# A change to a kernel

A Trainium2 kernel in Tile for eight cores. Each change is traced through the code before it is run; then its result is given, and at the end why.

## The inputs

From the reference program:

~~~python
D_MODEL = 2048
BATCH = 1
SEQ = 256
DEPTH = 2
GRID_W = 64
MLA_HEADS = 8
Q_LORA = 512
KV_LORA = 512
QK_NOPE = 128
QK_ROPE = 64
V_HEAD = 128
ROPE_THETA = 10000.0
Q_BLOCK = 128
NA_HEADS = 8
NA_HEAD_DIM = 128
NA_KH = 8
NA_KW = 16
D_FF = 4 * D_MODEL
EPS = 1e-6
MLA_W = MLA_HEADS * V_HEAD
NA_W = NA_HEADS * NA_HEAD_DIM
IN_WIDTHS = (Q_LORA, KV_LORA, QK_ROPE, NA_W, NA_W, NA_W, D_MODEL, D_MODEL)
IN_SPLITS = tuple(int(v) for v in np.cumsum(IN_WIDTHS)[:-1])
IN_TOTAL = int(sum(IN_WIDTHS))
kernel_name = "hybrid_mla_natten_sqrelu_encoder"
_drawn_inputs = setup_float32
def setup_float32(seed: int = 0) -> dict:
    key = jax.random.key(0)
    ks = jax.random.split(key, 16)
    f32 = jnp.float32
    def w(k, shape, fan_in):
        return jax.random.normal(k, shape, f32) * fan_in ** -0.5
    def gain(k, shape):
        return 1.0 + 0.01 * jax.random.normal(k, shape, f32)
    return {
        "x": jax.random.normal(ks[0], (BATCH, SEQ, D_MODEL), f32),
        "norm_mix": gain(ks[1], (DEPTH, D_MODEL)),
        "w_in": w(ks[2], (DEPTH, D_MODEL, IN_TOTAL), D_MODEL),
        "norm_qa": gain(ks[3], (DEPTH, Q_LORA)),
        "w_uq": w(ks[4], (DEPTH, Q_LORA, MLA_HEADS * (QK_NOPE + QK_ROPE)), Q_LORA),
        "norm_kva": gain(ks[5], (DEPTH, KV_LORA)),
        "w_ukv": w(ks[6], (DEPTH, KV_LORA, MLA_HEADS * (QK_NOPE + V_HEAD)), KV_LORA),
        "rpb": 0.02 * jax.random.normal(ks[7], (DEPTH, NA_HEADS, 2 * NA_KH - 1, 2 * NA_KW - 1), f32),
        "w_o_mla": w(ks[8], (DEPTH, MLA_W, D_MODEL), MLA_W),
        "w_o_na": w(ks[9], (DEPTH, NA_W, D_MODEL), NA_W),
        "w_out": w(ks[10], (DEPTH, D_MODEL, D_MODEL), D_MODEL),
        "norm_mlp": gain(ks[11], (DEPTH, D_MODEL)),
        "w_ff1": w(ks[12], (DEPTH, D_MODEL, D_FF), D_MODEL),
        "w_ff2": w(ks[13], (DEPTH, D_FF, D_MODEL), D_FF),
        "norm_final": gain(ks[14], (D_MODEL,)),
    }
def setup_float32(seed=0):
    import zlib
    import numpy as np
    out = dict(_drawn_inputs(seed))
    spreads = {}
    factors = {'norm_mix': 8.0,
     'norm_qa': 8.0,
     'norm_kva': 8.0,
     'rpb': 8.0,
     'norm_mlp': 4.886,
     'norm_final': 5.589}
    for name, (base, spread) in spreads.items():
        noise = np.random.default_rng([zlib.crc32(name.encode()), seed]).standard_normal(out[name].shape)
        drawn = base * np.exp(spread * noise) if base else spread * noise
        out[name] = __import__('jax').numpy.asarray(drawn.astype(out[name].dtype))
    for name, factor in factors.items():
        out[name] = (out[name] * factor).astype(out[name].dtype)
    return out
def setup_inputs():
    return {k: jnp.asarray(v).astype(jnp.bfloat16) for k, v in setup_float32(0).items()}
~~~

## The kernel

This version passes the check below. Parts that the changes do not touch are left out, as marked.

~~~python
import numpy as np
import concourse.bass as bass
from concourse import mybir
BF = mybir.dt.bfloat16
HF = mybir.dt.float16
FP = mybir.dt.float32
ALU = mybir.AluOpType
AF = mybir.ActivationFunctionType
AX = mybir.AxisListType
SYNC = (mybir.DependencyClass.Sync, mybir.DependencyReason.SCHED_ONLY)
ALL = ("core_a", "core_b", "hbm")
GROUPS = [list(range(8))]
EPS = 1e-6
D = 2048
S = 256
DEPTH = 2
CHAIN = 4
def input_shard_spec():
    return {
        "w_uq": (None, None, ALL),
        "w_ukv": (None, None, ALL),
        "rpb": (None, ALL, None, None),
        "w_o_mla": (None, None, ALL),
        "w_o_na": (None, None, ALL),
        "w_out": (None, None, ALL),
        "w_ff1": (None, None, ALL),
        "w_ff2": (None, ALL, None),
    }
# ... lines 29 to 36 left out
    cs = np.clip(c - 8, 0, 48)
# ... lines 38 to 46 left out
def kernel(tc, ins, outs):
    nc = tc.nc
    out = outs[0]
    with (
        tc.sbuf_pool(name="const", bufs=1) as cst,
        tc.sbuf_pool(name="wts", bufs=1) as wp,
        tc.sbuf_pool(name="act", bufs=1) as ap,
        tc.sbuf_pool(name="tmp", bufs=1) as tp,
        tc.psum_pool(name="acc", bufs=5) as pa,
        tc.psum_pool(name="sml", bufs=3) as pb,
    ):
        _body(nc, tc, ins, out, cst, wp, ap, tp, pa, pb)
def _body(nc, tc, ins, out, cst, wp, ap, tp, pa, pb):
    def acc(shape=(128, 512), dt=FP):
        return pa.tile(list(shape), dt, name="acc", tag="acc")
    def sml(shape=(128, 512), dt=FP):
        return pb.tile(list(shape), dt, name="sml", tag="sml")
    def tmp(shape, dt, name, bufs=1):
        return tp.tile(list(shape), dt, name=name, tag=name, bufs=bufs)
    E = mybir.EngineType
    region = tc.manual_schedule(engines={E.PE, E.DVE, E.Activation, E.SP})
    region.__enter__()
    mm = nc.tensor.matmul
    xn = ap.tile([128, 2, D], BF, name="xn", tag="me")
# ... lines 71 to 77 left out
    ctab = cst.tile([128, 704], FP, name="ctab")
    nc.scalar.dma_start(out=ctab[:, 448:704], in_=tabs[:, 448:704])
    growa = cst.tile([32, 128], BF, name="growa")
    growb = cst.tile([48, 128], BF, name="growb")
# ... lines 82 to 89 left out
    idf = ctab[:, 448:576]
    idh = cst.tile([128, 128], HF, name="idh")
    idb = cst.tile([128, 128], BF, name="idb")
    jb = cst.tile([128, 128], BF, name="jb")
    onesf = cst.tile([128, 128], FP, name="onesf")
    nc.vector.memset(onesf[:], 1.0)
    mh = cst.tile([128, 4], FP, name="mh")
# ... lines 97 to 99 left out
    W = [{} for _ in range(DEPTH)]
    chain = []
    depth = [CHAIN]
    hold = [None]
    def wdma(dst, src):
        i = nc.sync.dma_start(out=dst, in_=src)
        if len(chain) >= depth[0]:
            tc.add_manual_dep(i.ins, chain[-depth[0]].ins.name, mybir.DependencyInfo(*SYNC), reason="weight stream")
        if hold[0] is not None:
            tc.add_manual_dep(i.ins, hold[0], mybir.DependencyInfo(*SYNC), reason="behind the exchanges")
            hold[0] = None
        chain.append(i)
    wcols = {"c": (0, 128), "q": (1088, 128), "k": (2112, 128), "v": (3136, 128), "ga": (4160, 256), "gb": (6208, 256)}
    def load_in(l, names):
        win = ins["w_in"][l].rearrange("(k p) n -> p k n", p=128)
        for nm in names:
            base, n = wcols[nm]
            wide = 136 if nm == "v" else n
            t = wp.tile([128, 16, wide], BF, name="wi_" + nm, tag="wi_" + nm)
            pieces = 4
            for i in range(pieces):
                ks = slice(i * 16 // pieces, (i + 1) * 16 // pieces)
                wdma(t[:, ks, 0:n], win[:, ks, bass.ds(pid * n + base, n)])
            if nm == "v":
                wdma(t[:, :, 128:136], win[:, :, bass.ds(pid * 8 + 1024, 8)])
            W[l][nm] = t
    def load_up(l):
        w = W[l]
        uq = wp.tile([128, 4, 256], BF, name="uq", tag="uq")
        s = ins["w_uq"][l].rearrange("(k p) n -> p k n", p=128)
        wdma(uq[:, :, 0:192], s)
        wdma(uq[:, :, 192:256], s[:, :, 128:192])
        w["uq"] = uq
        w["ukv"] = wp.tile([128, 4, 256], BF, name="ukv", tag="ukv")
        wdma(w["ukv"][:], ins["w_ukv"][l].rearrange("(k p) n -> p k n", p=128))
    def load_o(l):
        w = W[l]
        to = wp.tile([128, 16, 256], BF, name="ff", tag="ff", bufs=8)
        w["w_o_na"], w["w_o_mla"] = to[:, 0:8], to[:, 8:16]
        w["w_out"] = wp.tile([128, 16, 256], BF, name="ff", tag="ff", bufs=8)
        for nm, k in (("w_o_na", 8), ("w_o_mla", 8), ("w_out", 16)):
            s = ins[nm][l].rearrange("(k p) n -> p k n", p=128)
            for i in range(k // 4):
                wdma(w[nm][:, 4 * i:4 * i + 4], s[:, 4 * i:4 * i + 4])
    def load_ff1(l, q):
        s = ins["w_ff1"][l].rearrange("(k p) n -> p k n", p=128)
        t = wp.tile([128, 16, 256], BF, name="ff", tag="ff", bufs=8)
        for i in range(4):
            wdma(t[:, 4 * i:4 * i + 4], s[:, 4 * i:4 * i + 4, q * 256:(q + 1) * 256])
        W[l].setdefault("ff1", []).append(t)
    def load_ff2(l, q):
        s = ins["w_ff2"][l].rearrange("(j p) n -> p j n", p=128)
        t = wp.tile([128, 8, 512], BF, name="ff", tag="ff", bufs=8)
        for i in range(4):
            wdma(t[:, 2 * i:2 * i + 2], s[:, 2 * i:2 * i + 2, q * 512:(q + 1) * 512])
        W[l].setdefault("ff2", []).append(t)
# ... lines 156 to 160 left out
    skew = nc.dram_tensor("rpb_pad", [30 * 127], BF)
# ... lines 162 to 164 left out
    bias_l = [cst.tile([128, 2, 4, 64], BF, name=f"bias{l}") for l in range(DEPTH)]
    def load_bias(l):
        for qy in range(4):
            base = (l * 15 + 7 - qy) * 127
            v = skew[base:base + 4 * 127]
            src = bass.AP(tensor=v.tensor, offset=v.offset, ap=[[1, 64], [127, 4], [1, 64]])
            nc.sync.dma_start(out=bias_l[l][64 * (qy % 2):64 * (qy % 2) + 64, qy // 2], in_=src)
# ... lines 172 to 182 left out
    gain = cst.tile([128, 80], FP, name="gain")
    def gain_T(rows, n, o):
        p = sml((128, 1024), BF)
        nc.tensor.transpose(p[:, 0:n], rows[:], idb[0:n, 0:n])
        nc.vector.tensor_copy(out=gain[:, o:o + n], in_=p[:, 0:n])
    gmix = lambda l, c: own[:, 2 * l + c:2 * l + c + 1]
    gmlp = lambda l, c: own[:, 4 + 2 * l + c:5 + 2 * l + c]
    gc = lambda l: own[:, 8 + l:9 + l]
    def rsqrt_mean(dst, src, n, fac=None):
        nc.vector.tensor_scalar(out=dst, in0=src, scalar1=1.0 / n if fac is None else fac, scalar2=EPS, op0=ALU.mult, op1=ALU.add)
        nc.gpsimd.tensor_tensor(out=dst, in0=dst, in1=mh[:, 0:dst.free_size()], op=ALU.pow)
    def bcast_mm(nat, dst):
        p = sml()
        mm(p[:, 0:128], nat.broadcast_to([128, 128]), idf, start=True, stop=True)
        nc.scalar.copy(out=dst, in_=p[:, 0:128])
    def sumsq_T(src, n, dst):
        sq = tmp([128, 256], FP, "sq", bufs=2)
        nc.scalar.activation(out=sq[:, 0:n * 128], in_=src, func=AF.Square)
        def fin():
            p = sml()
            for i in range(n):
                mm(p[:, 0:1], sq[:, i * 128:(i + 1) * 128], onesf[:, 0:1], start=(i == 0), stop=(i == n - 1))
            nc.vector.tensor_copy(out=dst, in_=p[:, 0:1])
        return fin
    def send(cc, dst, src, sem):
        inc = cc.remote_dma_broadcast_einops(dst, src, remote_sem=cc.sems[sem], repeat="R p f -> S p R f")
        cc.wait_inc(cc.sems[sem], inc, acquire=[dst])
    def total(dst, src):
        nc.vector.tensor_reduce(out=dst, in_=src.rearrange("p r o -> p (r o)"), axis=AX.X, op=ALU.add)
    ue = ap.tile([128, 2, 8, 2, 128], HF, name="ue", tag="ue")
    uk = lambda h: ue[:, h].rearrange("p r c t -> p (r c) t")
    xs = ap.tile([128, 2, D], HF, name="xs", tag="xe")
    rn = [tmp([128, 1], FP, f"rn{t}") for t in range(2)]
    def sq_part(t):
        ss = tmp([128, 2], FP, f"ss{t}")
        junk = ap.tile([128, D], HF, name="junk", tag="ce")
        CS = 1152
        nc.scalar.activation(out=junk[:, 0:CS], in_=xn[:, t, 0:CS], func=AF.Square, accum_out=ss[:, 0:1])
        nc.vector.scalar_tensor_tensor(out=junk[:, CS:D], in0=xn[:, t, CS:D], scalar=1.0, in1=xn[:, t, CS:D],
                                       op0=ALU.mult, op1=ALU.mult, accum_out=ss[:, 1:2])
        return ss
    def rs_part(t, ss):
        nc.vector.tensor_tensor(out=rn[t][:], in0=ss[:, 0:1], in1=ss[:, 1:2], op=ALU.add)
        rsqrt_mean(rn[t][:], rn[t][:], D)
    def xs_part(t):
        for b in range(2):
            nc.vector.tensor_scalar(out=xs[:, t, b * 1024:(b + 1) * 1024], in0=xn[:, t, b * 1024:(b + 1) * 1024],
                                    scalar1=rn[t][:], scalar2=None, op0=ALU.mult)
    def t_part(t, b):
        p = acc((128, 8, 128), HF)
        for k in range(8):
            nc.tensor.transpose(p[:, k], xs[:, t, (8 * b + k) * 128:(8 * b + k + 1) * 128], idh[:])
        nd = 8 if b == 0 else 2
        nc.vector.tensor_tensor(out=uk(t)[:, 8 * b:8 * b + nd], in0=p[:, 0:nd],
                                in1=gain[:, 8 * b:8 * b + nd].unsqueeze(2).broadcast_to([128, nd, 128]), op=ALU.mult)
        for k in range(8 * b + nd, 8 * b + 8):
            nc.scalar.activation(out=uk(t)[:, k], in_=p[:, k - 8 * b], func=AF.Copy, scale=gain[:, k:k + 1])
    s0 = sq_part(0)
    rs_part(0, s0)
# ... lines 242 to 251 left out
    xown = ap.tile([128, 2, 256], BF, name="xown", tag="xnat")
    nc.gpsimd.tensor_copy(out=xown[:], in_=xn[:, :, bass.ds(gpid * 256, 256)])
    own = cst.tile([128, 10], FP, name="own")
    for l in range(DEPTH):
        nc.vector.tensor_copy(out=own[:, 2 * l:2 * l + 2], in_=gain[:, bass.ds(vpid * 2 + 16 * l, 2)])
        nc.vector.tensor_copy(out=own[:, 4 + 2 * l:6 + 2 * l], in_=gain[:, bass.ds(vpid * 2 + (32 + 16 * l), 2)])
        nc.vector.tensor_copy(out=own[:, 8 + l:9 + l], in_=gain[:, bass.ds(vpid + (64 + 8 * l), 1)])
    nc.vector.tensor_copy(out=jb[:], in_=ctab[:, 576:704])
    xT = ap.tile([128, 2, 2, 128], FP, name="xT", tag="xT")
    rin = [None, None]
    rinv = [None, None]
    rb = [None, None]
    rbn = tmp([128, 2], FP, "rbn")
    rbv = tmp([128, 2], FP, "rbv")
    H = (0, 1)
    def mix_tiles():
        return ap.tile([128, 2, 8, 128], HF, name="ce", tag="ce"), ap.tile([128, 2, 8, 9], FP, name="c2e", tag="c2e")
    for l in range(DEPTH):
        w = W[l]
        last = l == DEPTH - 1
        def proj(p, wt, o, h):
            u = uk(h)
            for k in range(16):
                mm(p, wt[:, k, o:o + 128], u[:, k], start=(k == 0), stop=(k == 15))
        qa = tmp([128, 2, 128], HF, "na0")
        ka = tmp([128, 2, 128], HF, "na1")
        vn = tmp([128, 2, 128], HF, "vn")
        c2 = [tmp([128, 9], FP, f"c2{h}") for h in H]
        kpe = tmp([128, 2, 128], HF, "kpe")
        th = [[tmp([128, 2, 128], HF, f"th{g}{h}") for h in H] for g in "ab"]
        if l == 0:
            ce, c2e = mix_tiles()
            block = tc.collective(replica_groups=GROUPS, shared_outs=[ce[:], c2e[:]], sems=4)
            cc = block.__enter__()
        def lat(h, cc):
            ps = acc()
            proj(ps[:, 0:128], w["c"], 0, h)
            cp = tmp([128, 128], HF, f"cp{h}")
            nc.vector.tensor_scalar(out=cp[:], in0=ps[:, 0:128], scalar1=gc(l), scalar2=None, op0=ALU.mult)
            send(cc, ce[:, h], cp[:], 2 * h)
            return sumsq_T(ps[:, 0:128], 1, c2[h][:, 0:1])
        held = {}
        def na_qk(nm, h, first=None):
            if first is not False:
                ps = acc()
                proj(ps[:, 0:128], w[nm], 0, h)
                held[nm, h] = ps
            if first is True:
                return
            ps = held.pop((nm, h))
            d, sc = (qa, 128 ** -0.5) if nm == "q" else (ka, 1.0)
            if rb[h] is None:
                nc.scalar.mul(d[:, h], ps[:, 0:128], sc)
            else:
                nc.vector.scalar_tensor_tensor(out=d[:, h], in0=ps[:, 0:128], scalar=sc, in1=rb[h], op0=ALU.mult, op1=ALU.mult)
        def na_v(h):
            ps = acc()
            u = uk(h)
            for k in range(16):
                mm(ps[:, 0:136], u[:, k], w["v"][:, k], start=(k == 0), stop=(k == 15))
            sc = rbn[:, h:h + 1]
            nc.scalar.activation(out=c2[h][:, 1:9], in_=ps[:, 128:136], func=AF.Copy, scale=sc)
            nc.scalar.activation(out=vn[:, h], in_=ps[:, 0:128], func=AF.Copy, scale=sc)
            send(cc, c2e[:, h], c2[h][:], 2 * h + 1)
        def k_rope():
            kd = tmp([128, 2, 4, 32], HF, "kd")
            r1 = tmp([128, 2, 64], FP, "r1")
            r2 = tmp([128, 2, 64], FP, "r2")
            four = lambda x: x.rearrange("p h (r i) -> p h r i", i=8)
            for dst, o in ((r1, 0), (r2, 32)):
                for a in range(2):
                    nc.vector.tensor_tensor(out=four(dst[:, :, 32 * a:32 * a + 32]), in0=c2e[:, :, 4 * a:4 * a + 4, 1:9],
                                            in1=four(rnat[:, :, o:o + 32]), op=ALU.mult)
            dup = lambda x: x.unsqueeze(2).broadcast_to([128, 2, 2, 32])
            nc.vector.tensor_tensor(out=kd[:, :, 0:4:3], in0=dup(r1[:, :, 0:32]), in1=dup(r2[:, :, 32:64]), op=ALU.subtract)
            nc.vector.tensor_tensor(out=kd[:, :, 1:3], in0=dup(r1[:, :, 32:64]), in1=dup(r2[:, :, 0:32]), op=ALU.add)
            return kd
        def k_rope_T(kd):
            p = sml((128, 1024), HF)
            for h in H:
                nc.tensor.transpose(p[:, h * 128:(h + 1) * 128], kd[:, h].rearrange("p a b -> p (a b)"), idh[:])
            nc.scalar.copy(out=kpe[:].rearrange("p a b -> p (a b)"), in_=p[:, 0:256])
        def gate(g, h, c):
            ps = acc()
            proj(ps[:, 0:128], w["ga" if g == 0 else "gb"], c * 128, h)
            src = ps[:, 0:128]
            if rb[h] is not None:
                gr = tmp([128, 128], FP, "gr", bufs=2)
                nc.vector.tensor_tensor(out=gr[:], in0=src, in1=rb[h], op=ALU.mult)
                src = gr[:]
            nc.scalar.activation(out=th[g][h][:, c], in_=src, func=AF.Tanh, scale=0.5)
        def soft(pS, scales):
            st = [tmp([128, 4], FP, f"st{t}") for t in H]
            P = [tmp([128, 256], HF, f"P{t}") for t in H]
            sc = [1.0 if scales is None else scales[t] for t in H]
            for t in H:
                nc.vector.reduce_max(out=st[t][:, 0:1], in_=pS[t][:, 0:256], axis=AX.X)
                nc.vector.tensor_scalar(out=st[t][:, 1:2], in0=st[t][:, 0:1], scalar1=sc[t], scalar2=-1.0, op0=ALU.mult, op1=ALU.mult)
                nc.scalar.activation(out=P[t][:], in_=pS[t][:, 0:256], func=AF.Exp, bias=st[t][:, 1:2], scale=sc[t], accum_out=st[t][:, 2:3])
            for t in H:
                nc.vector.reciprocal(out=st[t][:, 3:4], in_=st[t][:, 2:3])
                nc.vector.tensor_scalar(out=P[t][:], in0=P[t][:], scalar1=st[t][:, 3:4], scalar2=None, op0=ALU.mult)
            return P
        def tp_(P, t, act=False):
            PT = tmp([128, 2, 128], HF, f"PT{t}")
            pt = sml((128, 1024), HF)
            for b in range(2):
                nc.tensor.transpose(pt[:, b * 128:(b + 1) * 128], P[:, b * 128:(b + 1) * 128], idh[:])
            if t == 0 or act:
                nc.scalar.copy(out=PT[:].rearrange("p b t -> p (b t)"), in_=pt[:, 0:256])
            else:
                nc.vector.tensor_copy(out=PT[:].rearrange("p b t -> p (b t)"), in_=pt[:, 0:256])
            return PT
        def pv(PT, v, dst, act=False):
            po = sml()
            for t in H:
                for b in range(2):
                    mm(po[:, t * 128:(t + 1) * 128], v[:, b], PT[t][:, b], start=(b == 0), stop=(b == 1))
            if act:
                nc.scalar.copy(out=dst, in_=po[:, 0:256])
            else:
                nc.vector.tensor_copy(out=dst, in_=po[:, 0:256])
        def add_mask(l):
            b = bias_l[l][:].rearrange("p t y x -> p (t y) x")
            nc.vector.tensor_tensor(out=b, in0=b, in1=maskt.unsqueeze(1).broadcast_to([128, 8, 64]), op=ALU.add)
        def scores():
            pS = []
            for t in H:
                p = acc()
                mm(p[:, 0:256], jb[:], bias_l[l][:, t].rearrange("p y x -> p (y x)"), start=True, stop=False)
                mm(p[:, 0:256], qa[:, t], ka[:].rearrange("p a b -> p (a b)"), start=False, stop=True)
                pS.append(p)
            return soft(pS, None)
        if l == 0:
            f0 = lat(0, cc)
            f1 = lat(1, cc)
            na_qk("q", 0)
            f0()
            na_qk("q", 1)
            f1()
            na_qk("k", 0)
            nc.vector.memset(rbn[:], 1.0)
            nc.vector.memset(rbv[:], 1.0 / 512)
            for h in H:
                rt, rbt = tmp([128, 1], FP, f"rin{h}"), tmp([128, 128], FP, f"rin0{h}")
                nc.vector.reciprocal(out=rt[:], in_=rn[h][:])
                bcast_mm(rn[h][:], rbt[:])
                rin[h], rinv[h] = rbt[:], rt[:]
            na_qk("k", 1)
            na_v(0)
            add_mask(0)
            na_v(1)
            block.__exit__(None, None, None)
        else:
            factor, factor_mm = fac
            d0 = factor(0)
            f0 = lat(0, cc)
            factor_mm(0, d0, lambda: (na_qk("q", 0, True), na_qk("k", 0, True)))
            na_qk("q", 0, False)
            na_qk("k", 0, False)
            f0()
            fin_b = res_b()
            na_v(0)
            fin_b()
            gate(0, 0, 0)
            gate(0, 0, 1)
            gate(1, 0, 0)
            d1 = factor(1)
            f1 = lat(1, cc)
            factor_mm(1, d1, lambda: (na_qk("k", 1, True),))
            na_qk("k", 1, False)
            f1()
            na_v(1)
            block.__exit__(None, None, None)
            na_qk("q", 1)
        oen = ap.tile([128, 8, 256], HF, name="oen", tag="oen")
        oem = ap.tile([128, 2, 8, 128], HF, name="oem", tag="oem")
        me = ap.tile([128, 2, 8, 2, 128], HF, name="me", tag="me")
        xe = ap.tile([128, 2, 8, 2, 128], HF, name="xe", tag="xe")
        se = ap.tile([128, 2, 8, 1], FP, name="se", tag="se")
        block = tc.collective(replica_groups=GROUPS, shared_outs=[oen[:], oem[:], me[:], xe[:], se[:]], sems=13)
        cc = block.__enter__()
        Pn = scores()
# ... lines 435 to 437 left out
        qpT = tmp([128, 2, 128], HF, "qpT")
        vm = tmp([128, 2, 128], HF, "vm")
        flat = lambda x: x.rearrange("p a b -> p (a b)")
        pq, pk = acc(), acc()
        for o in range(2):
            for h in H:
                for j in range(4):
                    mm(pq[:, o * 256 + h * 128:o * 256 + (h + 1) * 128], uq[:, j, o * 128:(o + 1) * 128], ce[:, h, j], start=(j == 0), stop=(j == 3))
        for h in H:
            for j in range(4):
                mm(pk[:, h * 128:(h + 1) * 128], ukv[:, j, 0:128], ce[:, h, 4 + j], start=(j == 0), stop=(j == 3))
        for h in H:
            for j in range(4):
                mm(pk[:, 256 + h * 128:256 + (h + 1) * 128], ce[:, h, 4 + j], ukv[:, j, 128:256], start=(j == 0), stop=(j == 3))
        nc.scalar.copy(out=flat(qnT[:]), in_=pq[:, 0:256])
        nc.vector.tensor_tensor(out=flat(qpT[:]), in0=pq[:, 256:512], in1=tq, op=ALU.mult)
        sn = tmp([128, 2, 2], FP, "sn")
        nc.vector.tensor_reduce(out=sn[:], in_=c2e[:, :, :, 0].rearrange("p h (g r) -> p h g r", g=2), axis=AX.X, op=ALU.add)
        nc.vector.tensor_tensor(out=sn[:], in0=sn[:], in1=rbv[:].unsqueeze(2).broadcast_to([128, 2, 2]), op=ALU.mult)
        nc.vector.tensor_scalar(out=sn[:], in0=sn[:], scalar1=EPS, scalar2=None, op0=ALU.add)
        for g in (1, 0):
            nc.gpsimd.tensor_tensor(out=sn[:, :, g], in0=sn[:, :, g], in1=mh[:, 0:2], op=ALU.pow)
        kd = k_rope()
        nc.vector.tensor_tensor(out=sn[:], in0=sn[:], in1=rbn[:].unsqueeze(2).broadcast_to([128, 2, 2]), op=ALU.mult)
        sq_ = tmp([128, 2], FP, "scq")
        nc.vector.tensor_scalar(out=sq_[:], in0=sn[:, :, 0], scalar1=192 ** -0.5, scalar2=None, op0=ALU.mult)
        scq = [sq_[:, h:h + 1] for h in H]
        op_ = tmp([128, 2, 2, 128], HF, "op")
        PT = [tp_(Pn[t], t, True) for t in H]
        if l == 0:
            gate(0, 0, 0)
            gate(0, 0, 1)
        else:
            gate(1, 0, 1)
        k_rope_T(kd)
        skb = tmp([128, 2, 128], FP, "skb")
        p = sml()
        for h in H:
            mm(p[:, h * 128:(h + 1) * 128], sn[:, h, 1:2].broadcast_to([128, 128]), idf, start=True, stop=True)
        nc.scalar.copy(out=flat(skb[:]), in_=p[:, 0:256])
        nc.vector.tensor_tensor(out=flat(knT[:]), in0=pk[:, 0:256], in1=flat(skb[:]), op=ALU.mult)
        pv(PT, vn, flat(op_[:, 0]), True)
        send(cc, oen[:], flat(op_[:, 0]), 0)
        for h in H:
            nc.scalar.activation(out=vm[:, h], in_=pk[:, 256 + h * 128:384 + h * 128], func=AF.Copy, scale=sn[:, h, 1:2])
        pS = []
        for t in H:
            p = acc()
            mm(p[:, 0:256], qpT[:, t], kpe[:].rearrange("p a b -> p (a b)"), start=True, stop=False)
            mm(p[:, 0:256], qnT[:, t], knT[:].rearrange("p a b -> p (a b)"), start=False, stop=True)
            pS.append(p)
        Pm = soft(pS, scq)
        gate(0, 1, 0)
        gate(0, 1, 1)
        if l == 0:
            gate(1, 0, 0)
        PT = [tp_(Pm[t], t) for t in H]
        pv(PT, vm, flat(op_[:, 1]))
        for t in H:
            send(cc, oem[:, t], op_[:, 1, t], 1 + t)
        if l == 0:
            gate(1, 0, 1)
        if l == 0:
            p = sml((128, 2, 2, 128), BF)
            for t in range(2):
                for c in range(2):
                    nc.tensor.transpose(p[:, t, c], xown[:, t, c * 128:(c + 1) * 128], idb[:])
            nc.vector.tensor_copy(out=xT[:], in_=p[:])
        hs = [tmp([128, 8, 128], HF, f"hs{h}") for h in H]
        yr = [ap.tile([128, 8, 256], HF, name=f"yr{h}", tag=f"yr{h}") for h in H]
        def y_na(h):
            t2 = tmp([128, 2, 128], FP, f"t2{h}")
            ps = acc()
            for c in range(2):
                for j in range(8):
                    mm(ps[:, c * 128:(c + 1) * 128], w["w_o_na"][:, j, c * 128:(c + 1) * 128], oen[:, j, h * 128:(h + 1) * 128],
                       start=(j == 0), stop=(j == 7))
            def evict():
                nc.vector.scalar_tensor_tensor(out=t2[:], in0=th[1][h][:], scalar=1.0, in1=ps[:, 0:256].rearrange("p (c t) -> p c t", c=2),
                                               op0=ALU.add, op1=ALU.mult)
                return t2
            return evict
        def y_mla(h, t2, cc):
            t1 = tmp([128, 2, 128], FP, "t1")
            mg = tmp([128, 2, 128], HF, f"mg{h}")
            for c in range(2):
                ps = acc()
                for j in range(8):
                    mm(ps[:, 0:128], w["w_o_mla"][:, j, c * 128:(c + 1) * 128], oem[:, h, j], start=(j == 0), stop=(j == 7))
                nc.vector.scalar_tensor_tensor(out=t1[:, c], in0=th[0][h][:, c], scalar=1.0, in1=ps[:, 0:128], op0=ALU.add, op1=ALU.mult)
                nc.vector.tensor_tensor(out=mg[:, c], in0=t1[:, c], in1=t2[:, c], op=ALU.add)
                send(cc, me[:, h, :, c], mg[:, c], 3 + 2 * h + c)
        sent = [None]
        def w_out(h, cc):
            ps = [acc() for _ in range(2)]
            for ci in range(2):
                for c in range(2):
                    for r in range(8):
                        mm(ps[c][:, 0:128], w["w_out"][:, 2 * r + ci, c * 128:(c + 1) * 128], me[:, h, r, ci],
                           start=(r == 0 and ci == 0), stop=(r == 7 and ci == 1))
            xg = tmp([128, 2, 128], HF, f"xg{h}")
            sx = tmp([128, 1], FP, f"sx{h}")
            for c in range(2):
                nc.vector.scalar_tensor_tensor(out=xT[:, h, c], in0=ps[c][:, 0:128], scalar=0.5, in1=xT[:, h, c], op0=ALU.mult, op1=ALU.add)
                i = nc.vector.scalar_tensor_tensor(out=xg[:, c], in0=xT[:, h, c], scalar=gmlp(l, c), in1=rin[h], op0=ALU.mult, op1=ALU.mult)
                sent[0] = i.ins.name
                send(cc, xe[:, h, :, c], xg[:, c], 7 + 2 * h + c)
            fin = sumsq_T(xT[:, h].rearrange("p c t -> p (c t)"), 2, sx[:])
            def done():
                fin()
                send(cc, se[:, h], sx[:], 11 + h)
            return done
        def ff1(h, jj):
            ps = [acc() for _ in range(2)]
            order = [(j2, ci) for ci in range(2) for j2 in range(2)] if jj == 0 else [(j2, ci) for j2 in range(2) for ci in range(2)]
            for j2, ci in order:
                for r in range(8):
                    mm(ps[j2][:, 0:128], w["ff1"][jj][:, 2 * r + ci, j2 * 128:(j2 + 1) * 128], xe[:, h, r, ci],
                       start=(r == 0 and ci == 0), stop=(r == 7 and ci == 1))
            for j2 in range(2):
                zr = tmp([128, 128], FP, "zr", bufs=3)
                nc.scalar.activation(out=zr[:], in_=ps[j2][:, 0:128], func=AF.Relu, scale=0.25)
                nc.vector.tensor_tensor(out=hs[h][:, 2 * jj + j2], in0=zr[:], in1=zr[:], op=ALU.mult)
        def ff2_part(h, r, first=False):
            wt = w["ff2"][r // 2]
            o = 256 * (r % 2)
            if last:
                ps = acc()
                for j in range(8):
                    mm(ps[:, 0:256], hs[h][:, j], wt[:, j, o:o + 256], start=(j == 0), stop=(j == 7))
                parts = [(slice(0, 256), ps[:, 0:256])]
            elif first:
                pc = [acc() for _ in range(2)]
                for js in (range(7), range(7, 8)):
                    for c in range(2):
                        for j in js:
                            mm(pc[c][:, 0:128], wt[:, j, o + c * 128:o + c * 128 + 128], hs[h][:, j], start=(j == 0), stop=(j == 7))
                parts = [(slice(c * 128, (c + 1) * 128), pc[c][:, 0:128]) for c in range(2)]
            else:
                ps = acc()
                for c in range(2):
                    for j in range(8):
                        mm(ps[:, c * 128:(c + 1) * 128], wt[:, j, o + c * 128:o + c * 128 + 128], hs[h][:, j],
                           start=(j == 0), stop=(j == 7))
                parts = [(slice(0, 256), ps[:, 0:256])]
            for cs, p in parts:
                if r % 2:
                    nc.vector.tensor_copy(out=ys[h][:, r, cs], in_=p)
                else:
                    nc.scalar.copy(out=ys[h][:, r, cs], in_=p)
        def exchange(dst, src, cc, sem):
            inc = cc.remote_dma_broadcast_einops(dst, src, remote_sem=cc.sems[sem], rearrange="R P S F -> S P R F")
            cc.wait_inc(cc.sems[sem], inc, acquire=[dst])
        def fold(h):
            ps = acc()
            for r in range(8):
                mm(ps[:, 0:256], idh[:], yr[h][:, r], start=(r == 0), stop=(r == 7))
            return ps
        rm = [tmp([128, 1], FP, f"rm{h}") for h in H]
        rm2 = [tmp([128, 1], FP, f"rm2{h}") for h in H]
        ri = [tmp([128, 1], FP, f"ri{h}") for h in H]
        ys = [tmp([128, 8, 256], HF, f"ys{h}") for h in H]
        rf2 = [tmp([128, 128], FP, f"rf2{h}") for h in H] if not last else None
        rmb = [tmp([128, 128], FP, f"rmb{h}") for h in H] if not last else None
        xnat = ap.tile([128, 2, 256], FP, name="xnat", tag="xnat") if last else None
        ta = y_na(0)()
        eb = y_na(1)
        gate(1, 1, 0)
        y_mla(0, ta, cc)
        gate(1, 1, 1)
        y_mla(1, eb(), cc)
        if not last:
            load_ff2(l, 2)
        f0 = w_out(0, cc)
        if last:
            hold[0] = sent[0]
            load_ff2(l, 1)
            load_ff2(l, 2)
        f1 = w_out(1, cc)
        load_ff2(l, 3)
        if not last:
            load_in(l + 1, ["c", "q", "k", "v", "ga"])
            load_up(l + 1)
            load_in(l + 1, ["gb"])
        def stats():
            for h in H:
                total(rm[h][:], se[:, h])
                rsqrt_mean(rm[h][:], rm[h][:], D)
                nc.vector.tensor_tensor(out=rm2[h][:], in0=rm[h][:], in1=rinv[h], op=ALU.mult)
                nc.vector.tensor_scalar(out=rm2[h][:], in0=rm2[h][:], scalar1=rm2[h][:], scalar2=16.0, op0=ALU.mult, op1=ALU.mult)
                if not last:
                    nc.vector.reciprocal(out=ri[h][:], in_=rm[h][:])
        def rm_bcast():
            for h in H:
                bcast_mm(rm[h][:], rmb[h][:])
                bcast_mm(rm2[h][:], rf2[h][:])
        def to_nat():
            for t in H:
                p = sml()
                for c in range(2):
                    nc.tensor.transpose(p[:, c * 128:(c + 1) * 128], xT[:, t, c], idf)
                nc.vector.tensor_copy(out=xnat[:, t], in_=p[:, 0:256])
        ff1(0, 0)
        f0()
        f1()
        block.__exit__(None, None, None)
        ff1(0, 1)
        if not last:
            ff1(1, 0)
            ff1(1, 1)
        ff1(0, 2)
        stats()
        ff1(0, 3)
        if not last:
            add_mask(1)
        se = ap.tile([128, 2, 8, 2 if last else 1], FP, name="se2", tag="se2")
        if not last:
            ue = ap.tile([128, 2, 8, 2, 128], HF, name="ue", tag="ue")
            ce, c2e = mix_tiles()
            block = tc.collective(replica_groups=GROUPS, shared_outs=[yr[0][:], yr[1][:], ue[:], se[:], ce[:], c2e[:]], sems=13)
            cc = block.__enter__()
            def factor(h):
                rn, rv, rt = rbn[:, h:h + 1], rbv[:, h:h + 1], tmp([128, 1], FP, f"rin{h}")
                total(rn, se[:, h])
                rsqrt_mean(rn, rn, D)
                nc.vector.reciprocal(out=rt[:], in_=rn)
                nc.vector.tensor_tensor(out=rn, in0=rn, in1=ri[h][:], op=ALU.mult)
                nc.vector.tensor_scalar(out=rv, in0=rn, scalar1=rn, scalar2=1.0 / 512, op0=ALU.mult, op1=ALU.mult)
                rinv[h] = rt[:]
                return rn
            def factor_mm(h, rn, before):
                before()
                rbt = tmp([128, 128], FP, f"rb{h}")
                bcast_mm(rn, rbt[:])
                rb[h] = rbt[:]
                nc.vector.tensor_tensor(out=rmb[h][:], in0=rmb[h][:], in1=rbt[:], op=ALU.mult)
                rin[h] = rmb[h][:]
            def residual(h, l=l):
                ps = fold(h)
                y = tmp([128, 2, 128], FP, "y")
                us = tmp([128, 2, 128], HF, f"mg{h}")
                sx = tmp([128, 1], FP, f"sx{h}")
                nc.vector.tensor_tensor(out=y[:], in0=ps[:, 0:256].rearrange("p (c t) -> p c t", c=2),
                                        in1=rf2[h][:].unsqueeze(1).broadcast_to([128, 2, 128]), op=ALU.mult)
                nc.vector.tensor_tensor(out=xT[:, h], in0=y[:], in1=xT[:, h], op=ALU.add)
                for c in range(2):
                    nc.vector.scalar_tensor_tensor(out=us[:, c], in0=xT[:, h, c], scalar=gmix(l + 1, c), in1=rmb[h][:],
                                                   op0=ALU.mult, op1=ALU.mult)
                send(cc, ue[:, h].rearrange("p r c t -> p r (c t)"), us[:].rearrange("p c t -> p (c t)"), 7 + 2 * h)
                fin = sumsq_T(xT[:, h].rearrange("p c t -> p (c t)"), 2, sx[:])
                def done():
                    fin()
                    send(cc, se[:, h], sx[:], 8 + 2 * h)
                return done
            ff1(1, 2)
            rm_bcast()
# ... lines 694 to 698 left out
            exchange(yr[0][:], ys[0][:], cc, 11)
            depth[0] = 3
            load_o(l + 1)
            load_ff1(l + 1, 0)
            load_ff1(l + 1, 1)
            for r in range(8):
                if r == 3:
                    fin_a = residual(0)
                ff2_part(1, r)
                if r == 4:
                    fin_a()
            exchange(yr[1][:], ys[1][:], cc, 12)
            res_b = lambda: residual(1)
            fac = (factor, factor_mm)
            for q in range(2, 4):
                load_ff1(l + 1, q)
            load_ff2(l + 1, 0)
        else:
            gf = tmp([128, 256], BF, "gf")
            nc.gpsimd.dma_start(out=gf[:], in_=ins["norm_final"][bass.ds(gpid * 256, 256)].partition_broadcast(128))
            fe = ap.tile([128, 2, 8, 256], BF, name="fe", tag="ue")
            fin = ap.tile([128, 2, D], BF, name="fin", tag="xe")
            half = lambda t, c: t[:].rearrange("p r f -> p (r f)")[:, c * 1024:(c + 1) * 1024].rearrange("p (r f) -> p r f", f=128)
            sfs = [tmp([128, 2], FP, f"sf{t}") for t in H]
            fss = [tmp([128, 256], BF, f"fs{t}") for t in H]
            nc.vector.memset(sfs[0][:], 0.0)
            def ff2_cols(c, r):
                ps = acc()
                o = 256 * (r % 2) + c * 128
                for j in range(8):
                    mm(ps[:, 0:128], hs[1][:, j], w["ff2"][r // 2][:, j, o:o + 128], start=(j == 0), stop=(j == 7))
                if r % 2:
                    nc.vector.tensor_copy(out=half(ys[1], c)[:, r], in_=ps[:, 0:128])
                else:
                    nc.scalar.copy(out=half(ys[1], c)[:, r], in_=ps[:, 0:128])
            def finish(t, c0, n, src, acc_to, sem, sums):
                cs = slice(c0, c0 + n)
                ps = acc()
                for r in range(8):
                    mm(ps[:, 0:n], idh[:], src[:, r], start=(r == 0), stop=(r == 7))
                nc.vector.scalar_tensor_tensor(out=xnat[:, t, cs], in0=ps[:, 0:n], scalar=rm2[t][:], in1=xnat[:, t, cs],
                                               op0=ALU.mult, op1=ALU.add)
                sq = tmp([128, 256], FP, "sq", bufs=2)
                nc.scalar.activation(out=sq[:, 0:n], in_=xnat[:, t, cs], func=AF.Square, accum_out=sfs[t][:, acc_to:acc_to + 1])
                nc.vector.tensor_tensor(out=fss[t][:, cs], in0=xnat[:, t, cs], in1=gf[:, cs], op=ALU.mult)
                if sums:
                    send(cc, se[:, t], sfs[t][:], 6 + t)
                send(cc, fe[:, t, :, cs], fss[t][:, cs], sem)
            def final(t, pieces):
                rf = tmp([128, 1], FP, f"rf{t}")
                total(rf[:], se[:, t])
                rsqrt_mean(rf[:], rf[:], D)
                fl = fe[:, t].rearrange("p r f -> p (r f)")
                A = 1664
                n = A // pieces
                nc.scalar.activation(out=fin[:, t, A:2048], in_=fl[:, A:2048], func=AF.Copy, scale=rf[:])
                for k in range(pieces):
                    ks = slice(k * n, (k + 1) * n)
                    nc.vector.tensor_scalar(out=fin[:, t, ks], in0=fl[:, ks], scalar1=rf[:], scalar2=None, op0=ALU.mult)
                    nc.sync.dma_start(out=out[0, t * 128:(t + 1) * 128, ks], in_=fin[:, t, ks])
                nc.scalar.dma_start(out=out[0, t * 128:(t + 1) * 128, A:2048], in_=fin[:, t, A:2048])
            with tc.collective(replica_groups=GROUPS, shared_outs=[yr[0][:], yr[1][:], fe[:], se[:]], sems=8) as cc:
                for r in range(8):
                    if r == 3:
                        to_nat()
                    ff2_part(0, r)
                exchange(yr[0][:], ys[0][:], cc, 0)
                for jj in range(4):
                    ff1(1, jj)
                    if jj == 2:
                        finish(0, 0, 256, yr[0], 0, 3, True)
                for c in range(2):
                    for r in range(8):
                        if c == 1 and r == 2:
                            final(0, 1)
                        if c == 1 and r == 6:
                            finish(1, 0, 128, half(yr[1], 0), 0, 4, False)
                        ff2_cols(c, r)
                    exchange(half(yr[1], c), half(ys[1], c), cc, 1 + c)
                finish(1, 128, 128, half(yr[1], 1), 1, 5, True)
            final(1, 2)
    region.__exit__(None, None, None)
~~~

## The check

Each version is built for the chip and then run in the instruction-level simulator with its race detector on. The run must end, and the outputs must be finite and agree with the reference within bounds. A version can fail by a data race, a semaphore race, a deadlock, NaN or inf, wrong values, a read of memory that it has not written, or a refusal by the build. The simulator fills memory that was never written with NaN and refuses most reads of bytes that still belong to an earlier tile. Tile gives a tile its slot at its first write; tiles of one tag take their slots in the order in which the code first writes them, while other ready work may be reordered; a deadlock over slots is found when the kernel is built.

## Change 1, to the kernel above

~~~diff
--- before.py
+++ after.py
@@ -259,7 +259,7 @@
     nc.vector.tensor_copy(out=jb[:], in_=ctab[:, 576:704])
     xT = ap.tile([128, 2, 2, 128], FP, name="xT", tag="xT")
     rin = [None, None]
-    rinv = [None, None]
+    rinv = tmp([128, 2], FP, "rinv")
     rb = [None, None]
     rbn = tmp([128, 2], FP, "rbn")
     rbv = tmp([128, 2], FP, "rbv")
@@ -331,15 +331,19 @@
             for h in H:
                 nc.tensor.transpose(p[:, h * 128:(h + 1) * 128], kd[:, h].rearrange("p a b -> p (a b)"), idh[:])
             nc.scalar.copy(out=kpe[:].rearrange("p a b -> p (a b)"), in_=p[:, 0:256])
-        def gate(g, h, c):
+        def gate(g, h, c, defer=False):
             ps = acc()
             proj(ps[:, 0:128], w["ga" if g == 0 else "gb"], c * 128, h)
-            src = ps[:, 0:128]
-            if rb[h] is not None:
-                gr = tmp([128, 128], FP, "gr", bufs=2)
-                nc.vector.tensor_tensor(out=gr[:], in0=src, in1=rb[h], op=ALU.mult)
-                src = gr[:]
-            nc.scalar.activation(out=th[g][h][:, c], in_=src, func=AF.Tanh, scale=0.5)
+            def evict():
+                src = ps[:, 0:128]
+                if rb[h] is not None:
+                    gr = tmp([128, 128], FP, "gr", bufs=2)
+                    nc.vector.tensor_tensor(out=gr[:], in0=src, in1=rb[h], op=ALU.mult)
+                    src = gr[:]
+                nc.scalar.activation(out=th[g][h][:, c], in_=src, func=AF.Tanh, scale=0.5)
+            if defer:
+                return evict
+            evict()
         def soft(pS, scales):
             st = [tmp([128, 4], FP, f"st{t}") for t in H]
             P = [tmp([128, 256], HF, f"P{t}") for t in H]
@@ -393,10 +397,10 @@
             nc.vector.memset(rbn[:], 1.0)
             nc.vector.memset(rbv[:], 1.0 / 512)
             for h in H:
-                rt, rbt = tmp([128, 1], FP, f"rin{h}"), tmp([128, 128], FP, f"rin0{h}")
-                nc.vector.reciprocal(out=rt[:], in_=rn[h][:])
+                rbt = tmp([128, 128], FP, f"rin0{h}")
+                nc.vector.reciprocal(out=rinv[:, h:h + 1], in_=rn[h][:])
                 bcast_mm(rn[h][:], rbt[:])
-                rin[h], rinv[h] = rbt[:], rt[:]
+                rin[h] = rbt[:]
             na_qk("k", 1)
             na_v(0)
             add_mask(0)
@@ -451,17 +455,18 @@
                 mm(pk[:, 256 + h * 128:256 + (h + 1) * 128], ce[:, h, 4 + j], ukv[:, j, 128:256], start=(j == 0), stop=(j == 3))
         nc.scalar.copy(out=flat(qnT[:]), in_=pq[:, 0:256])
         nc.vector.tensor_tensor(out=flat(qpT[:]), in0=pq[:, 256:512], in1=tq, op=ALU.mult)
-        sn = tmp([128, 2, 2], FP, "sn")
-        nc.vector.tensor_reduce(out=sn[:], in_=c2e[:, :, :, 0].rearrange("p h (g r) -> p h g r", g=2), axis=AX.X, op=ALU.add)
-        nc.vector.tensor_tensor(out=sn[:], in0=sn[:], in1=rbv[:].unsqueeze(2).broadcast_to([128, 2, 2]), op=ALU.mult)
-        nc.vector.tensor_scalar(out=sn[:], in0=sn[:], scalar1=EPS, scalar2=None, op0=ALU.add)
-        for g in (1, 0):
-            nc.gpsimd.tensor_tensor(out=sn[:, :, g], in0=sn[:, :, g], in1=mh[:, 0:2], op=ALU.pow)
+        sa = tmp([128, 2, 2], FP, "sa")
+        snk, snq = tmp([128, 2], FP, "snk"), tmp([128, 2], FP, "snq")
+        nc.vector.tensor_reduce(out=sa[:], in_=c2e[:, :, :, 0].rearrange("p h (g r) -> p g h r", g=2), axis=AX.X, op=ALU.add)
+        for dst, g in ((snk, 1), (snq, 0)):
+            nc.vector.tensor_tensor(out=dst[:], in0=sa[:, g], in1=rbv[:], op=ALU.mult)
+        for dst in (snk, snq):
+            nc.vector.tensor_scalar(out=dst[:], in0=dst[:], scalar1=EPS, scalar2=None, op0=ALU.add)
+            nc.gpsimd.tensor_tensor(out=dst[:], in0=dst[:], in1=mh[:, 0:2], op=ALU.pow)
         kd = k_rope()
-        nc.vector.tensor_tensor(out=sn[:], in0=sn[:], in1=rbn[:].unsqueeze(2).broadcast_to([128, 2, 2]), op=ALU.mult)
-        sq_ = tmp([128, 2], FP, "scq")
-        nc.vector.tensor_scalar(out=sq_[:], in0=sn[:, :, 0], scalar1=192 ** -0.5, scalar2=None, op0=ALU.mult)
-        scq = [sq_[:, h:h + 1] for h in H]
+        nc.vector.tensor_tensor(out=snk[:], in0=snk[:], in1=rbn[:], op=ALU.mult)
+        nc.vector.scalar_tensor_tensor(out=snq[:], in0=snq[:], scalar=192 ** -0.5, in1=rbn[:], op0=ALU.mult, op1=ALU.mult)
+        scq = [snq[:, h:h + 1] for h in H]
         op_ = tmp([128, 2, 2, 128], HF, "op")
         PT = [tp_(Pn[t], t, True) for t in H]
         if l == 0:
@@ -473,13 +478,13 @@
         skb = tmp([128, 2, 128], FP, "skb")
         p = sml()
         for h in H:
-            mm(p[:, h * 128:(h + 1) * 128], sn[:, h, 1:2].broadcast_to([128, 128]), idf, start=True, stop=True)
+            mm(p[:, h * 128:(h + 1) * 128], snk[:, h:h + 1].broadcast_to([128, 128]), idf, start=True, stop=True)
         nc.scalar.copy(out=flat(skb[:]), in_=p[:, 0:256])
         nc.vector.tensor_tensor(out=flat(knT[:]), in0=pk[:, 0:256], in1=flat(skb[:]), op=ALU.mult)
         pv(PT, vn, flat(op_[:, 0]), True)
         send(cc, oen[:], flat(op_[:, 0]), 0)
         for h in H:
-            nc.scalar.activation(out=vm[:, h], in_=pk[:, 256 + h * 128:384 + h * 128], func=AF.Copy, scale=sn[:, h, 1:2])
+            nc.scalar.activation(out=vm[:, h], in_=pk[:, 256 + h * 128:384 + h * 128], func=AF.Copy, scale=snk[:, h:h + 1])
         pS = []
         for t in H:
             p = acc()
@@ -488,10 +493,11 @@
             pS.append(p)
         Pm = soft(pS, scq)
         gate(0, 1, 0)
-        gate(0, 1, 1)
         if l == 0:
             gate(1, 0, 0)
+        ev = gate(0, 1, 1, True)
         PT = [tp_(Pm[t], t) for t in H]
+        ev()
         pv(PT, vm, flat(op_[:, 1]))
         for t in H:
             send(cc, oem[:, t], op_[:, 1, t], 1 + t)
@@ -593,9 +599,9 @@
             for r in range(8):
                 mm(ps[:, 0:256], idh[:], yr[h][:, r], start=(r == 0), stop=(r == 7))
             return ps
-        rm = [tmp([128, 1], FP, f"rm{h}") for h in H]
-        rm2 = [tmp([128, 1], FP, f"rm2{h}") for h in H]
-        ri = [tmp([128, 1], FP, f"ri{h}") for h in H]
+        rm = tmp([128, 2], FP, "rm")
+        rm2 = tmp([128, 2], FP, "rm2")
+        ri = tmp([128, 2], FP, "ri")
         ys = [tmp([128, 8, 256], HF, f"ys{h}") for h in H]
         rf2 = [tmp([128, 128], FP, f"rf2{h}") for h in H] if not last else None
         rmb = [tmp([128, 128], FP, f"rmb{h}") for h in H] if not last else None
@@ -611,6 +617,9 @@
         f0 = w_out(0, cc)
         if last:
             hold[0] = sent[0]
+            depth[0] = CHAIN
+            load_ff1(l, 3)
+            load_ff2(l, 0)
             load_ff2(l, 1)
             load_ff2(l, 2)
         f1 = w_out(1, cc)
@@ -619,18 +628,17 @@
             load_in(l + 1, ["c", "q", "k", "v", "ga"])
             load_up(l + 1)
             load_in(l + 1, ["gb"])
-        def stats():
-            for h in H:
-                total(rm[h][:], se[:, h])
-                rsqrt_mean(rm[h][:], rm[h][:], D)
-                nc.vector.tensor_tensor(out=rm2[h][:], in0=rm[h][:], in1=rinv[h], op=ALU.mult)
-                nc.vector.tensor_scalar(out=rm2[h][:], in0=rm2[h][:], scalar1=rm2[h][:], scalar2=16.0, op0=ALU.mult, op1=ALU.mult)
-                if not last:
-                    nc.vector.reciprocal(out=ri[h][:], in_=rm[h][:])
+        def stats(se=se):
+            nc.vector.tensor_reduce(out=rm[:], in_=se[:].rearrange("p h r o -> p h (r o)"), axis=AX.X, op=ALU.add)
+            rsqrt_mean(rm[:], rm[:], D)
+            nc.vector.tensor_tensor(out=rm2[:], in0=rm[:], in1=rinv[:], op=ALU.mult)
+            nc.vector.scalar_tensor_tensor(out=rm2[:], in0=rm2[:], scalar=16.0, in1=rm2[:], op0=ALU.mult, op1=ALU.mult)
+            if not last:
+                nc.vector.reciprocal(out=ri[:], in_=rm[:])
         def rm_bcast():
             for h in H:
-                bcast_mm(rm[h][:], rmb[h][:])
-                bcast_mm(rm2[h][:], rf2[h][:])
+                bcast_mm(rm[:, h:h + 1], rmb[h][:])
+                bcast_mm(rm2[:, h:h + 1], rf2[h][:])
         def to_nat():
             for t in H:
                 p = sml()
@@ -646,8 +654,9 @@
             ff1(1, 0)
             ff1(1, 1)
         ff1(0, 2)
-        stats()
         ff1(0, 3)
+        if not last:
+            stats()
         if not last:
             add_mask(1)
         se = ap.tile([128, 2, 8, 2 if last else 1], FP, name="se2", tag="se2")
@@ -657,13 +666,12 @@
             block = tc.collective(replica_groups=GROUPS, shared_outs=[yr[0][:], yr[1][:], ue[:], se[:], ce[:], c2e[:]], sems=13)
             cc = block.__enter__()
             def factor(h):
-                rn, rv, rt = rbn[:, h:h + 1], rbv[:, h:h + 1], tmp([128, 1], FP, f"rin{h}")
+                rn, rv = rbn[:, h:h + 1], rbv[:, h:h + 1]
                 total(rn, se[:, h])
                 rsqrt_mean(rn, rn, D)
-                nc.vector.reciprocal(out=rt[:], in_=rn)
-                nc.vector.tensor_tensor(out=rn, in0=rn, in1=ri[h][:], op=ALU.mult)
+                nc.vector.reciprocal(out=rinv[:, h:h + 1], in_=rn)
+                nc.vector.tensor_tensor(out=rn, in0=rn, in1=ri[:, h:h + 1], op=ALU.mult)
                 nc.vector.tensor_scalar(out=rv, in0=rn, scalar1=rn, scalar2=1.0 / 512, op0=ALU.mult, op1=ALU.mult)
-                rinv[h] = rt[:]
                 return rn
             def factor_mm(h, rn, before):
                 before()
@@ -710,9 +718,7 @@
             exchange(yr[1][:], ys[1][:], cc, 12)
             res_b = lambda: residual(1)
             fac = (factor, factor_mm)
-            for q in range(2, 4):
-                load_ff1(l + 1, q)
-            load_ff2(l + 1, 0)
+            load_ff1(l + 1, 2)
         else:
             gf = tmp([128, 256], BF, "gf")
             nc.gpsimd.dma_start(out=gf[:], in_=ins["norm_final"][bass.ds(gpid * 256, 256)].partition_broadcast(128))
@@ -736,7 +742,7 @@
                 ps = acc()
                 for r in range(8):
                     mm(ps[:, 0:n], idh[:], src[:, r], start=(r == 0), stop=(r == 7))
-                nc.vector.scalar_tensor_tensor(out=xnat[:, t, cs], in0=ps[:, 0:n], scalar=rm2[t][:], in1=xnat[:, t, cs],
+                nc.vector.scalar_tensor_tensor(out=xnat[:, t, cs], in0=ps[:, 0:n], scalar=rm2[:, t:t + 1], in1=xnat[:, t, cs],
                                                op0=ALU.mult, op1=ALU.add)
                 sq = tmp([128, 256], FP, "sq", bufs=2)
                 nc.scalar.activation(out=sq[:, 0:n], in_=xnat[:, t, cs], func=AF.Square, accum_out=sfs[t][:, acc_to:acc_to + 1])
@@ -759,6 +765,8 @@
                 nc.scalar.dma_start(out=out[0, t * 128:(t + 1) * 128, A:2048], in_=fin[:, t, A:2048])
             with tc.collective(replica_groups=GROUPS, shared_outs=[yr[0][:], yr[1][:], fe[:], se[:]], sems=8) as cc:
                 for r in range(8):
+                    if r == 1:
+                        stats()
                     if r == 3:
                         to_nat()
                     ff2_part(0, r)
@@ -769,7 +777,7 @@
                         finish(0, 0, 256, yr[0], 0, 3, True)
                 for c in range(2):
                     for r in range(8):
-                        if c == 1 and r == 2:
+                        if c == 0 and r == 3:
                             final(0, 1)
                         if c == 1 and r == 6:
                             finish(1, 0, 128, half(yr[1], 0), 0, 4, False)
~~~

### Trace

1. Hunks in diff order.
   - `rinv`: a list of two tiles becomes one [128,2] FP tile, new tag "rinv".
   - `gate`: gains `defer`; the DVE multiply and Tanh move into `evict()`.
   - Layer 0 setup: the reciprocals write `rinv[:, h:h+1]`; tags "rin0" and "rin1" go.
   - `sn` and `scq` are replaced by `sa` [128,2,2], `snk` and `snq` [128,2].
   - The `skb` matmul and the `vm` scale read `snk`.
   - `gate(0, 1, 1)` goes after `gate(1, 0, 0)`, with its eviction after `tp_`.
   - `rm`, `rm2`, `ri` become single [128,2] tiles.
   - In the last layer, `depth[0] = CHAIN`, `load_ff1(l, 3)` and `load_ff2(l, 0)` come after `w_out(0)`; layer 0's tail loses those two loads (tag "ff", 8 slots).
   - `stats` is batched and binds `se=se`; it is called after `ff1(0, 3)` in layer 0 and at `r == 1` inside the last collective in layer 1.
   - `rm_bcast`, `factor` and `finish` index columns.
   - `final(0, 1)` moves from c=1, r=2 to c=0, r=3.

2. `rinv`: are both columns written before the whole tile is read? In layer 0 the loop `for h in H` writes columns 0 and 1, and `stats` reads `in1=rinv[:]` much later. In layer 1 `factor(0)` and `factor(1)` overwrite columns 0 and 1, both before the second collective opens; layer 1's `stats` comes after that. Layer 0's `stats` is issued before either overwrite, and both sit on DVE, with Tile tracking write-after-read on the tile. No printed line still uses `rinv[h]` as a list element. The tile is created before the layer loop, so both layers share one tile and no slot is contested.

3. `factor` is a closure from layer 0 that runs in layer 1. Which `ri` does it see? Names in `_body` bind late, and `ri = tmp([128, 2], FP, "ri")` is rebound in layer 1. The calls `d0 = factor(0)` and `d1 = factor(1)` stand near the top of layer 1, ahead of that line, so they see layer 0's `ri`, written by `nc.vector.reciprocal(out=ri[:], in_=rm[:])`. `se` and `cc` are likewise still layer 0's second collective there. Layer 1's `ri` is neither written nor read, so it never needs a slot.

4. `stats(se=se)`: which `se`? The default is evaluated at `def`, before `se = ap.tile([128, 2, 8, 2 if last else 1], FP, name="se2", ...)`. So it is the [128,2,8,1] tile that `f0()` and `f1()` fill. This matters in layer 1, where the call now follows the rebind: without the default it would have read se2, shape [128,2,8,2] and not yet written. With it, the input "p h (r o)" is [128,2,8], reduced over 8 into [128,2]. `f0()`, `f1()` and `block.__exit__` precede the call in both layers. Tags "se" and "se2" differ, so se2 does not take its slot.

5. `stats` arithmetic. `rsqrt_mean(rm[:], rm[:], D)` uses `mh[:, 0:2]`; `mh` has four columns, and the old `sn` code already used two of them with the same meaning. Pool touches only SBUF here, as the Trainium skill's GPSIMD page requires. Next `rm2 = rm * rinv`, then `(rm2*16)*rm2` = 16·rm2², equal to the old `(rm2*rm2)*16`. The in-place operand is read element by element at the index being written, so no element is read after its overwrite.

6. Consumers of `rm` and `rm2`. In layer 0 `rm_bcast()` comes after `ff1(1, 2)`, later than the new call. Each column `rm[:, h:h + 1]` is [128,1] and broadcasts to [128,128] as before. In layer 1 the first reader is `finish(0, ...)` at `jj == 2`, after the eight `ff2_part(0, r)` trips; `stats` ran at r=1. `rm2[:, t:t + 1]` is a per-partition fp32 scalar at a 4-byte step, legal. Layer 1's `rm` reuses the one slot after layer 0's broadcasts, long finished.

7. `sa`, `snk`, `snq`. `c2e[:, :, :, 0]` is [128,2,8]; "p h (g r) -> p g h r" gives [128,2,2,4], reduced to `sa` indexed [g,h]. `sa[:, g]` is [128,2] over h, multiplied by `rbv` [128,2] over h: for g=1 it gives sum over r=4..7 times rbv[h], the old `sn[:, h, 1]`. EPS and the power follow per tile. Then `snk *= rbn`, and `snq = snq * 192**-0.5 * rbn`, the old `scq`. Every use agrees: `snk[:, h:h + 1]` in the `skb` matmul and as the `vm` scale, `snq[:, h:h + 1]` in `soft`. Could DVE read `snk` before Pool finishes the power? Both go through the same tile, so Tile adds the wait. Lines 435 to 437 are left out; no printed line mentions `sn` after the change.

8. Deferred gate: can PSUM tag "acc" (5 slots) close a cycle? `pS` holds two acc tiles whose last readers, max and Exp, are emitted in `soft` before the gates. `gate(0,1,0)` and in layer 0 `gate(1,0,0)` evict at once. The deferred tile is held across two `tp_` calls, which take only "sml". `ev()` comes before `pv`, also "sml". No acc is requested between projection and eviction. PE order is projection then transposes; ACT order is PT0 copy then Tanh. Each waits only on earlier work. In layer 1 `rb[1]` is already set, so `gr` is used as before. `th[0][1][:, 1]` is first read in `y_mla(1, ...)`, later. Two engines do not meet in that bank: Tile orders the projection before its evictor.

9. "ff" slots, in first-write order on the one SP stream. Layer 1 has to, w_out, ff1_0, ff1_1, ff1_2, then ff1_3, ff2_0, ff2_1, ff2_2, ff2_3. The order is unchanged; only the issue point of two moves. With the new order, ff1_3 and ff2_0 take slots freed by layer 0 ff2 tiles, last read in layer 0's `ff2_part(1, r)`. ff2_2 is the tile that needs the slot of layer 1's `to`, whose last readers `y_na` and `y_mla` were issued before `w_out(0)`. ff2_3 needs `w_out`'s slot and is issued after `w_out(1)`. The lists fill as ff1 0,1,2,3 and ff2 0,1,2,3, so the indices hold. The first `ff1` call using `w["ff1"][3]` is `ff1(0, 3)`, after the load.

   Does the hold close a cycle? `sent[0]` names the DVE op of `w_out(0)`, which depends on `w_out`, `me` and `rin`, not on ff1_3. Only the first piece takes it; it is then cleared. `chain[-4]` always names an earlier DMA, so depth 4 in place of 3 only loosens the stream.

10. `final(0, 1)` at c=0, r=3. Its inputs are `se[:, 0]` and `fe[:, 0]`, sent by each core's `finish(0, ...)` at `jj == 2`, before this loop. `send` emits the `wait_inc` with `acquire=[dst]` there, semaphores 6 and 3, each used once. Peers' `finish(0)` depends on `yr[0]`, exchanged before the `jj` loop, and on nothing issued after c=0, r=3 on this core. So no core waits on another's later half, although DVE, ACT and SP may stall there.

11. Does the early `final` write `fin` over live `xe`? `fin` shares tag "xe". Its last readers are `ff1(1, jj)`, jj up to 3, all issued before the c loop, so the slot is released by earlier PE work. Both tiles are 8192 bytes per partition. `fin[:, 0]` and `fin[:, 1]` are disjoint, and `final(1, 2)` stays last. The output rows differ too.

12. Space: the merged tiles replace more, equally small ones; growth is nil or negative.

13. Weighing: every moved read has its writer ahead of it under the same name, and no wait looks forward. The riskiest new access is layer 1's `stats` reading `se` after the name is rebound; `def stats(se=se)` closes it. The next is `fin` over `xe`, closed by the `jj` loop standing first. The left-out lines could hold a stale name, but nothing printed points there. The forecast is a pass.

Verdict before the run: it passes the check (chance of passing: 90 in 100).

### Result

The version passed the check.

## Why change 1 passed

A near version read memory that it had not written, or went out of bounds:

~~~text
concourse.bass_interp.WorkerFailure: Worker process crashed during simulation: 1 (exit code 1), 5 (exit code 1), 7 (exit code 1)
Worker 1 raised RuntimeError: Attempt to read data for sbuf tensor se2_2713 (id: 251) accessed memory that's potentially conflicting with
- se2_1336 (line 662, id: 143)
(The other workers' errors are in this exception's `raised`, and on stderr.)
~~~

From that version to this one:

~~~diff
--- before.py
+++ after.py
@@ -629,5 +629,5 @@
             load_up(l + 1)
             load_in(l + 1, ["gb"])
-        def stats():
+        def stats(se=se):
             nc.vector.tensor_reduce(out=rm[:], in_=se[:].rearrange("p h r o -> p h (r o)"), axis=AX.X, op=ALU.add)
             rsqrt_mean(rm[:], rm[:], D)
~~~

The change moves layer 1's `stats()` from before the line `se = ap.tile([128, 2, 8, 2 if last else 1], FP, name="se2", tag="se2")` to `if r == 1:` inside the last collective. By then the name `se` in `_body` means the new tile. `def stats(se=se):` evaluates its default at the `def`, while `se` is still the tile that `f0()` and `f1()` fill with the sums of squares, so the reduction reads [128,2,8,1] of delivered data.

With plain `def stats():` the lookup happens at the call. The near version's message fits that: a read of `se2_2713` met bytes potentially conflicting with an earlier `se2_1336`. The message's line 662 is, by the hunk numbers, the line `se = ap.tile(..., name="se2", tag="se2")`, which runs once per layer, so these are layer 1's and layer 0's tiles. Layer 1's tile is filled only by `send(cc, se[:, t], sfs[t][:], 6 + t)` in `finish`, which runs after `r == 1`, so its slot still held the earlier tile's bytes.

The kernel before the change also had a late-bound `def stats():`, protected because its call stood ahead of the rebind; layer 0's call still does. The deciding rule is Python's name binding, read from the code; the refusal of bytes of an earlier tile is stated in the check and shown by the message.

On a chip. No chip run of this version is shown, and a pass in the simulator leaves that open.

The trace in hindsight. The forecast was right. Step 4 decided it: it fixed when the default is evaluated, found the rebind ahead of layer 1's call and named the shape [128,2,8,2] that a late lookup would read. The near run confirms that failure.

Step 9 holds in "ff2_2 is the tile that needs the slot of layer 1's `to`" and "ff2_3 needs `w_out`'s slot". With 8 slots and ten tiles in the order it lists, ff2_0 is the seventh and ff2_1 the eighth, so ff2_2 is the ninth and follows `to`, ff2_3 the tenth and follows `w_out`, if slots rotate. That recount agrees with its words.

Step 3 is false in "still layer 0's second collective". Layer 0 opens three: the one under `if l == 0:`, the one with `oen`, and the one with `yr`, `ue` and `se`. At `factor(0)` and `factor(1)` the names `se` and `cc` belong to the third. The step's conclusion on `ri` does not depend on that count.

The pass settles the doubts on slots, the deferred gate and the early `final`. Steps 7 and 12 touched left-out lines or unsummed space.

To carry over. When a call to a nested function moves past a line that rebinds a name the function reads, check which tile the name means at the call, and whether a default argument has fixed it earlier.
